# A change to a kernel

A Trainium2 kernel in raw Bass. Each change is traced through the code before it is run; then its result is given, and at the end why.

## The inputs

From the reference program:

~~~python
D_MODEL = 1024
BATCH = 1
SEQ = 256
DEPTH = 2
GRID_W = 64
CTX_LEN = 256
Q_BLOCK = 128
ROPE_BASE = 10000.0
EPS = 1e-6
MLA_HEADS = 8
MLA_NOPE = 64
MLA_ROPE = 32
MLA_QK = MLA_NOPE + MLA_ROPE
MLA_V = 64
MLA_Q_RANK = 384
MLA_KV_RANK = 256
GQA_HEADS = 8
GQA_KV_HEADS = 2
GQA_GROUP = GQA_HEADS // GQA_KV_HEADS
GQA_DIM = 64
FOUR_GROUPS = 4
FOUR_GROUP_DIM = 128
FOUR_WIDTH = FOUR_GROUPS * FOUR_GROUP_DIM
D_FF = 2816
CONV_W = 3
N_BRANCH = 3
KV_COLS = MLA_KV_RANK + MLA_ROPE + 2 * GQA_KV_HEADS * GQA_DIM
Q_COLS = MLA_Q_RANK + GQA_HEADS * GQA_DIM
FOUR_START = KV_COLS + Q_COLS
GATE_START = FOUR_START + FOUR_WIDTH
IN_COLS = GATE_START + N_BRANCH * D_MODEL
A_HEADS = 8
A_HEAD_DIM = 64
A_WIDTH = A_HEADS * A_HEAD_DIM
DILATED_PATTERNS = ((128, 1), (512, 4), (2048, 16))
A_HALF_STEPS = 64
A_BLOCK = 64
REL_BUCKETS = 32
REL_MAX_DISTANCE = 1024
B_HEADS = 4
B_KEY_DIM = 128
B_VAL_DIM = 256
B_K_WIDTH = B_HEADS * B_KEY_DIM
B_V_WIDTH = B_HEADS * B_VAL_DIM
CHUNK = 32
def setup_inputs(seed=0):
    out = dict(first_inputs(seed))
    for name, value in second_inputs(seed + 1).items():
        if name != "x":
            out[name + "_2"] = value
    return out
def setup_inputs(seed=0):
    import zlib
    import numpy as np
    out = dict(_drawn_inputs(seed))
    spreads = {}
    factors = {'ctx': 2.968,
     'b_mod': 3.808,
     'g_norm1': 8.0,
     'g_norm2': 6.056,
     'g_cq': 8.0,
     'g_ckv': 8.0,
     'g_qn_mla': 8.0,
     'g_kn_mla': 8.0,
     'g_qn_gqa': 8.0,
     'g_kn_gqa': 8.0,
     'conv_b': 8.0,
     'gla_gate_up_2': 2.674,
     'gla_gate_bias_2': 7.741,
     'gla_norm_2': 28.764,
     'hgrn_lower_bounds_2': 8.0,
     'hgrn_norm_2': 25.542,
     'rel_bias_2': 8.0}
    for name, (base, spread) in spreads.items():
        noise = np.random.default_rng([zlib.crc32(name.encode()), seed]).standard_normal(out[name].shape)
        drawn = base * np.exp(spread * noise) if base else spread * noise
        out[name] = __import__('jax').numpy.asarray(drawn.astype(out[name].dtype))
    for name, factor in factors.items():
        out[name] = (out[name] * factor).astype(out[name].dtype)
    return out
~~~

## The kernel

This version passes the check below. Parts that the changes do not touch are left out, as marked.

~~~python
from contextlib import ExitStack
import concourse.bass as bass
import numpy as np
from concourse import mybir
F32 = mybir.dt.float32
F32R = mybir.dt.float32r
U32 = mybir.dt.uint32
ALU = mybir.AluOpType
ACT = mybir.ActivationFunctionType
AX = mybir.AxisListType
P = 128
D = 1024
KD = D // P
SEQ = 256
# ... lines 15 to 36 left out
KM = MIX // P
AT_QA, AT_KA, AT_VA, AT_QB, AT_KB, AT_VB = 0, 512, 1024, 1536, 2048, 2560
AT_LR, AT_GATE_AB = 3584, 3616
C_HEADS, C_DIM = 12, 128
C_WIDTH = C_HEADS * C_DIM
GROUP = 2
C_GROUPS = C_HEADS // GROUP
CHUNK = 32
CHUNKS = SEQ // CHUNK
# ... lines 46 to 53 left out
COLS = 256
CHUNK8 = KD * COLS
DOWN_ROWS = (6, 6, 5, 5)
AFTER_DOWN = tuple(COLS * k for k in DOWN_ROWS[1:] + (KD,))
OUT_ROWS = 6
# ... lines 59 to 71 left out
class Units:
# ... lines 73 to 83 left out
    def made_now(self):
        return self.made if self.loop is None else self.loop[0] * self.loop[1] + self.made
# ... lines 86 to 93 left out
    def leave(self, times):
        _, events, per, made, reads = self.loop
# ... lines 96 to 99 left out
class Tally:
# ... lines 101 to 110 left out
    def leave(self, times):
        _, per, n = self.loop
# ... lines 113 to 117 left out
    def next(self, loads=1):
# ... lines 119 to 138 left out
def two_block_kernel(nc, a, out):
    ctx = ExitStack()
    with ctx:
# ... lines 142 to 160 left out
        RAW, SPLIT, ACTS, X = (sum(SIZES[:i]) for i in range(4))
# ... lines 162 to 173 left out
        def view(at, *shape):
            return shaped(rows(P, at, int(np.prod(shape))), shape)
# ... lines 176 to 223 left out
        xT = parts("x_turned", ACTS, KD, SEQ)
        sgT = view(ACTS + 4096, KM, SEQ)
        resets = view(ACTS + 7168, 512)
        ones = view(ACTS + 7680, P)
        tri = nc.alloc_sbuf_tensor_at("tri", [P, 2, P], U32, offset=arena_at + 4 * (ACTS + 7840))
# ... lines 229 to 235 stand in the diff
        qbT, kbT = view(X + 17920, 4, SEQ), view(X + 18944, 4, SEQ)
        vb = view(X + 19968, 2, D)
        gate_ab = view(X + 22016, 2, 4, SEQ)
        lrT = rows(2 * GATE_RANK, X + 24064, SEQ)
        up_sb = shaped(rows(2 * GATE_RANK, X + 16384, 2 * 512), (2, 512))
# ... lines 241 to 248 left out
        c_in = [view(X + 17920 + i * 3072, 6, 512) for i in range(2)]
        C_Q, C_K, C_G, C_V = 0, 1, 3, 5
# ... lines 251 to 256 left out
        gemm_done = sem("gemm_done")
        bank_read = [sem(f"bank_read{i}") for i in range(GEMM_BANKS)]
        dve_done, act_done = sem("dve_done"), sem("act_done")
# ... lines 260 to 275 left out
        d_ready, exps_ready = sem("d_ready"), sem("exps_ready")
# ... lines 277 to 289 left out
        def _(pe):
            u = Units()
            ring = Ring(landed)
            fine = Tally(fine_ready)
# ... lines 294 to 296 left out
            def weights(loads=1):
                s, v = ring.next(loads)
# ... lines 299 to 302 left out
            def split_weights(k, n, loads=1):
                ring.next(loads)
                p = fine.n % PAIRS
                pe.wait_ge(fine_ready, fine.next())
# ... lines 307 to 313 left out
            def end(mm):
                mm.then_inc(gemm_done, 1)
                u.event()
            def evacuated(reads=None):
                for b in range(GEMM_BANKS):
                    if u.reads[b]:
                        pe.wait_ge(bank_read[b], u.reads_now(b) if reads is None else reads[b])
# ... lines 321 to 636 left out
            def features():
                w = split_weights(KD, COLS)
                for j in range(2):
                    feature_product(w, KD, j * P, xT, SEQ)
            def tokens():
                w = split_weights(KD, COLS)
                for t in range(2):
                    token_product(xT, t, w, COLS)
            def scan_scores(d):
                e_run, e_q, e_last, e_k, span2, span3 = decay[d]
                older, newer = (0, 1) if d == 0 else (1, 0)
                tiles = [(h, t) for t in range(2) for h in range(GROUP)]
                seen_next(qe_ready)
                ps = begin()
                for j, (h, t) in enumerate(tiles):
                    c = h * SEQ + t * P
                    nc.tensor.matmul(ps[:, j * P:(j + 1) * P], e_k[:, c:c + P], e_q[:, c:c + P], start=True, stop=True,
                                     skip_group_check=True)
                seen_next(kd_ready)
                seen_next(qd_ready)
                for j, (h, t) in enumerate(tiles):
                    c = h * SEQ + t * P
                    for pair in range(2):
                        sk, tq = [CHUNK * (2 * pair + side) for side in (older, newer)]
                        nc.tensor.matmul(ps[sk:sk + CHUNK, j * P + tq:j * P + tq + CHUNK], e_last[:, c + sk:c + sk + CHUNK],
                                         e_run[:, c + tq:c + tq + CHUNK], start=True, stop=True, skip_group_check=True)
                seen_next(span2_ready)
                for j, (h, t) in enumerate(tiles):
                    c = h * SEQ + t * P
                    sk, tq = 64 * older, 64 * newer
                    mm = nc.tensor.matmul(ps[sk:sk + 64, j * P + tq:j * P + tq + 64], span2[:, c + sk:c + sk + 64],
                                          span2[:, c + tq:c + tq + 64], start=True, stop=True, skip_group_check=True)
                end(mm)
                seen_next(span3_ready)
                ps = begin()
                for h in range(GROUP):
                    sk, tq = [h * SEQ + P * side for side in (older, newer)]
                    mm = nc.tensor.matmul(ps[:, h * P:(h + 1) * P], span3[:, sk:sk + P], span3[:, tq:tq + P], start=True, stop=True)
                end(mm)
                return list(u.reads)
# ... lines 677 to 689 left out
            def scan_norm(V):
# ... lines 691 to 693 left out
                for h in range(GROUP):
# ... lines 695 to 699 left out
            def mixer_out(ys):
                for c in range(D // COLS):
                    for part in range(2):
                        w = split_weights(OUT_ROWS, COLS)
                        if c == 0:
                            seen_next(y_ready, 1 if part else ys - 1)
                        if part == 0:
                            accs = [begin() for _ in range(2)]
                        for t in range(2):
                            mm = token_rows(accs[t][:, 0:COLS], y2T, OUT_ROWS * part, t, w, OUT_ROWS, COLS, part == 0, part == 1)
                            if part == 1:
                                end(mm)
                        if part == 0:
# ... lines 713 to 716 left out
            for _ in range(4):
                features()
            for _ in range(2):
                tokens()
# ... lines 721 to 725 left out
            for _ in range(2):
                features()
            evacuated()
            filled = [0]
            def fill():
                features() if filled[0] < 4 else tokens()
                filled[0] += 1
            def turned_out(i):
                if i % HEADS == HEADS - 1:
                    evacuated()
# ... lines 736 to 741 left out
            for _ in range(2):
                features()
            for grp in range(2):
                for d in range(2):
                    scored = scan_scores(d)
                    if grp == 0:
                        features()
                if grp:
                    scan_norm(B_VAL)
                scan_out(B_VAL, vb[:, :, grp * 512:(grp + 1) * 512], pb[6:8], scored)
            scan_norm(B_VAL)
            mixer_out(2 + 2)
            turn_x(X_UPDATES + 1, X_UPDATES + 2)
# ... lines 755 to 775 stand in the diff
            u = Units()
            ring = Ring(landed)
            coarse = Tally(coarse_ready)
            done = Tally(act_done)
            seen = {s: Tally(s) for s in (x_done, h_ready, raw_ready, ssh_ready, max_done, pT_done, mid_ready, lng_ready,
# ... lines 781 to 787 left out
            def take():
                b = u.bank()
                act.wait_ge(gemm_done, u.event())
                return b, pb[b]
            def skip(n=1):
                for _ in range(n):
                    u.bank()
                    u.event()
            def read(ins, b):
                ins.then_inc(bank_read[b], 1)
            def step(ins):
                ins.then_inc(act_done, 1)
                done.next()
            def settle():
                act.wait_ge(act_done, done.now())
            def evacuated():
                for b in range(GEMM_BANKS):
                    if u.reads[b]:
                        act.wait_ge(bank_read[b], u.reads_now(b))
            def seen_next(s, by=1):
                act.wait_ge(s, seen[s].next(by))
# ... lines 809 to 818 stand in the diff
            def coarse_of(dst):
                b, ps = take()
                n = dst.shape[1] * dst.shape[2]
                nc.scalar.copy(dst, ps[:, 0:n].rearrange("p (k t) -> p k t", k=dst.shape[1])).then_inc(act_coarse, 1)
            mod_chunks = [0]
            def mod_chunk(last=False):
                if mod_chunks[0]:
                    skip()
                if not last:
                    ring.next()
                    skip()
                    mod_chunks[0] += 1
            def sqrt_table():
                step(nc.scalar.activation(small[:, 94:95], eps[:, 0:1], ACT.Sqrt))
            def squares_of_x(nt, updates=None):
                for t in range(nt):
                    if updates:
                        act.wait_ge(x_done, updates - nt + t + 1)
                    step(nc.scalar.activation(squares[:, t * D:(t + 1) * D], x_tok[:, t, :], ACT.Square, accum_out=small[:, t:t + 1]))
            def norm(l, second, nt, updates):
# ... lines 839 to 841 left out
                settle()
                nc.scalar.activation(small[:, 4:4 + nt], small[:, 0:nt], ACT.Sqrt, scale=1.0 / D,
                                     bias=eps[:, 0:1]).then_inc(roots_ready, 1)
                if l == second == 0:
                    split(CHUNK8)
                act.wait_ge(mod_ready, 1 if l == second == 0 else 2)
                before = seen[h_ready].n
                for t in range(nt):
# ... lines 850 to 852 left out
                    for k in range(4):
                        m = nc.scalar.activation(affine[:, t % 2, k, :], ps[:, k * P:(k + 1) * P], ACT.Identity,
                                                 scale=mod_gain[:, l, second, k, t // 2:t // 2 + 1],
                                                 bias=mod_t[:, l, 3 * KD * second + k, t // 2:t // 2 + 1])
                        if k < 3:
                            step(m)
                    read(m, b)
                    act.wait_ge(bank_read[b], u.reads_now(b))
                    settle()
                    nc.scalar.copy(hT[0][:, 0:4, t * P:(t + 1) * P], affine[:, t % 2, 0:4, :]).then_inc(h_coarse, 1)
                    skip()
                    if not second:
                        if t == nt - 1:
                            split(CHUNK8)
                        if t >= 1:
                            copy_out(proj[:, t - 1, 0:COLS], n=COLS)
                if not second:
                    copy_out(proj[:, nt - 1, 0:COLS], n=COLS)
                seen[h_ready].next(nt)
            def project(l):
                full = items_of(l)
                for c in range(COLS, AT_GATE, COLS):
                    n = min(COLS, AT_GATE - c)
                    if c + COLS < AT_GATE:
                        split(KD * min(COLS, AT_GATE - c - COLS))
                    for t in range(4):
                        m = n if t < full else min(n, KV_COLS - c)
                        if m > 0 and t % 2 == 0:
                            copy_out(proj[:, t, c:c + m], n=m)
                        elif m > 0:
                            skip()
            def latents(l):
# ... lines 885 to 899 left out
                for t in range(4):
                    b, ps = take()
                    for k in range(2):
                        mm = nc.scalar.activation(latkv[:, k, t * P:(t + 1) * P], ps[:, k * P:(k + 1) * P], ACT.Identity,
                                                  scale=cols[:, 2 * l, T_CKV + k:T_CKV + k + 1])
# ... lines 905 to 907 left out
            def heads_prep(l):
# ... lines 909 to 912 left out
                def roots_of(which, kind):
                    heads, d = (GQA_HEADS_OF[kind], GQA_DIM) if which else (HEADS, MLA_QK)
                    scale, e = (1.0 / d, 0) if kind == "k" else (1.0, 1 + which)
                    seen_next(ssh_ready)
                    nc.scalar.activation(small[:, 16 + 8 * which:16 + 8 * which + heads], small[:, 8 * which:8 * which + heads],
                                         ACT.Sqrt, scale=scale, bias=eps[:, e:e + 1]).then_inc(rsh_ready, 1)
                def turned_mla(kind, t):
                    for h0 in range(0, HEADS, 4):
                        dst = kT[:, h0:h0 + 4, t * P:(t + 1) * P] if kind == "k" else qT[t][:, 0, h0:h0 + 4, :]
# ... lines 922 to 968 left out
            def heads_loop(heads, p_sb, pT_sb, keys_of, s_in, fill, fills, after):
                made = []
                for i in range(heads + 2):
# ... lines 972 to 980 left out
                    if i >= 2:
# ... lines 982 to 984 left out
                        if i >= 4:
                            act.wait_ge(gemm_done, made[i - 4])
# ... lines 987 to 1026 left out
            def ffn_up(l):
                ns = items_of(l) // 2
                n = items_of(l) * P
                def middle(acc, j, c):
                    b, ps = take()
                    nc.scalar.activation(acc[:, j, 0:n], ps[:, 0:n], ACT.Identity,
                                         scale=cols[:, 2 * l, bass.ds(c + T_TAP1, 1)],
                                         bias=cols[:, 2 * l + 1, bass.ds(c + T_CONVB, 1)]).then_inc(conv_mid, 1)
                    return b, u.reads_now(b)
                def pair(f, used):
# ... lines 1037 to 1039 left out
                    split(CHUNK8)
                    for j, (b, v) in enumerate(taps):
                        act.wait_ge(bank_read[b], v)
                        nc.scalar.activation(conv_a[:, j, 0:n], conv_a[:, j, 0:n], ACT.Silu).then_inc(silu_done, 1)
# ... lines 1044 to 1057 left out
            def ffn_down(l):
                nt = items_of(l)
                with act.Fori(0, D // COLS) as i:
# ... lines 1061 to 1063 left out
                    for part in range(4):
                        split(AFTER_DOWN[part])
                        if part < 3:
                            u.event()
                    skip(nt)
# ... lines 1069 to 1071 left out
            copy_out(cols[:, C_SHEET, 0:2 * KD], n=2 * KD)
            evacuated()
            nc.scalar.activation(sil_c[:, :, :], cols[:, C_SHEET, 0:2 * KD].rearrange("p (s k) -> p k s", s=2),
                                 ACT.Silu).then_inc(silu_ready, 1)
            act.wait_ge(x_loaded, 32)
            squares_of_x(4)
            skip(FIRST_MOD)
            [ring.next() for _ in range(FIRST_MOD)]
            for s in range(C_SHEET):
                copy_out(cols[:, s, 0:SHEET_ROWS[s]], n=SHEET_ROWS[s])
            skip(FIRST_MOD // 2 + 1)
            updates = 0
            for l in range(DEPTH):
# ... lines 1085 to 1090 left out
                if l == 0:
                    mod_chunk(last=True)
                    skip()
                split(SLOT, 3)
# ... lines 1095 to 1098 left out
                norm(l, 1, items_of(l), updates)
                ffn_up(l)
                ffn_down(l)
                updates += 4 * items_of(l)
                seen[y_ready].next(KD)
            def turn_x():
# ... lines 1105 to 1119 stand in the diff
                read(nc.scalar.copy(sT[:, 1, d * GROUP:(d + 1) * GROUP, :],
                                    ps[:, 0:GROUP * P].rearrange("p (h t) -> p h t", h=GROUP)), b)
            exps = [0]
            def exponentials(d, unit):
                run, mid, last, inv = decay[d][0:4]
                seen_next(d_ready, 3)
                n = 5 * exps[0]
# ... lines 1127 to 1133 stand in the diff
                nc.scalar.activation(run, run, ACT.Exp, scale=unit).then_inc(exps_ready, 1)
            def scan_norm(banks, scale):
                seen_next(scan_read)
                act.wait_ge(y_ready, seen[y_ready].n)
                for j, ps in enumerate(banks):
                    step(nc.scalar.activation(osb[:, j * 512:(j + 1) * 512], ps[:, :], ACT.Copy, scale=scale))
                for j, ps in enumerate(banks):
                    m = nc.scalar.activation(osq[:, j * 512:(j + 1) * 512], ps[:, :], ACT.Square, scale=scale)
                    if j < len(banks) - 1:
                        step(m)
                m.then_inc(o_sq, 1)
            def scan_root(V):
                b, ps = take()
                read(nc.scalar.activation(rsd, ps[:, :], ACT.Sqrt, scale=1.0 / V, bias=eps[:, 3:4]), b)
                seen[y_ready].next()
            def mixer_out(following):
                for c in range(D // COLS):
                    if c > 0:
                        split(OUT_ROWS * COLS)
                    u.event()
                    if c < D // COLS - 1:
                        split(OUT_ROWS * COLS)
                    elif following:
                        split(following)
                    skip(2)
# ... lines 1159 to 1164 left out
            split(CHUNK8)
            copy_out(lrT, 2 * GATE_RANK, SEQ)
            for dst in (qaT, kaT):
                for c in range(2):
                    features(ACT.Copy, lambda j: dst[:, 2 * c + j, :])
            for c in range(2):
                tokens(va[:, :, c * COLS:(c + 1) * COLS])
            skip(2 * B_HEADS)
            for d in range(2):
                features(ACT.Silu, lambda j: sgT[:, 2 * d + j, :])
                if d:
                    seen_next(lng_ready)
                evacuated()
                step(nc.scalar.activation(zt.rearrange("p (h t) -> p h t", h=B_HEADS), gate_ab[:, d, :, :], ACT.Abs))
                settle()
                step(nc.scalar.activation(zt, zt, ACT.Exp, scale=-1.0))
                settle()
                nc.scalar.activation(zt, zt, ACT.Ln, bias=1.0).then_inc(abs_ready, 1)
            filled = [0]
            def fill():
                c = filled[0]
                filled[0] += 1
                if c < 2:
                    features(ACT.Copy, lambda j: qbT[:, 2 * c + j, :], scale=B_KEY ** -0.5)
                elif c < 4:
                    features(ACT.Copy, lambda j: kbT[:, 2 * (c - 2) + j, :])
                else:
                    tokens(vb[:, :, (c - 4) * COLS:(c - 3) * COLS])
            def turned_out(i):
                if i % HEADS == HEADS - 1:
                    skip()
            heads_loop(2 * HEADS, pr2, prT2, lambda i: SEQ, s_sb, fill, AB_FILLS, turned_out)
            for c in range(2, 4):
                features(ACT.Silu, lambda j: sgT[:, 2 * c + j, :])
            exponentials(0, 1.0 / 16.0)
            seen[y_ready].next(2)
            for grp in range(2):
                for d in range(2):
                    scan_scores(d)
                    if (grp, d) != (1, 1):
                        exponentials(1 - d, 1.0 / 16.0)
                    if grp == 0:
                        features(ACT.Silu, lambda j: sgT[:, 2 * (4 + d) + j, :], following=OUT_ROWS * COLS if d else CHUNK8)
                if grp == 1:
                    split(OUT_ROWS * COLS)
# ... lines 1210 to 1212 left out
            mixer_out(CHUNK8)
            layer_norm()
            act.wait_ge(lb_diff, 1)
            nc.scalar.activation(lbv[:, 1, :], lbv[:, 0, :], ACT.Sigmoid).then_inc(lb_ready, 1)
            turn_x()
            def input_half(g, which):
                return lambda j: c_in[g % 2][:, which, j * SEQ:(j + 1) * SEQ]
            def log_gates(g):
# ... lines 1221 to 1258 stand in the diff
        def _(dve):
            u = Units()
            done = Tally(dve_done)
            coarse = Tally(coarse_ready)
            slots = [0]
# ... lines 1264 to 1266 left out
            def take():
                b = u.bank()
                dve.wait_ge(gemm_done, u.event())
                return b, pb[b]
            def skip(n=1):
                for _ in range(n):
                    u.bank()
                    u.event()
            def read(ins, b):
                ins.then_inc(bank_read[b], 1)
            def step(ins):
                ins.then_inc(dve_done, 1)
                done.next()
            def settle():
                dve.wait_ge(dve_done, done.now())
            def link(ins):
                step(ins)
                settle()
            def evacuated():
                for b in range(GEMM_BANKS):
                    if u.reads[b]:
                        dve.wait_ge(bank_read[b], u.reads_now(b))
            def seen_next(s, by=1):
                dve.wait_ge(s, seen[s].next(by))
            def copy_out(dst, m=P, n=512):
                b, ps = take()
                read(nc.vector.tensor_copy(dst, ps[0:m, 0:n]), b)
            def fine(size):
                s, p = slots[0] % RING, coarse.n % PAIRS
                slots[0] += 1
                dve.wait_ge(coarse_ready, coarse.next())
                nc.vector.tensor_tensor(w_fi[:, p, 0:size], raw_w[:, s, 0:size], w_co[:, p, 0:size].bitcast(F32),
                                        ALU.subtract).then_inc(fine_ready, 1)
# ... lines 1300 to 1305 left out
            def split_here(parts, src):
                link(nc.vector.tensor_copy(parts[0], src))
# ... lines 1308 to 1311 left out
            def made(unit):
                dve.wait_ge(gemm_done, unit[1])
                return unit[0], pb[unit[0]]
            def mod_out(unit, l, c, n):
                b, ps = made(unit)
# ... lines 1317 to 1320 left out
                link(nc.vector.tensor_reduce(mod_t[:, l, at, :], strips, AX.X, ALU.add))
# ... lines 1322 to 1341 left out
            def norm(l, second, nt):
# ... lines 1343 to 1345 left out
                for t in range(nt):
                    if t >= 2:
                        dve.wait_ge(gemm_done, used[t - 2])
# ... lines 1349 to 1390 left out
            def latents(l):
# ... lines 1392 to 1408 left out
                for t in range(4):
                    if t >= 2:
                        dve.wait_ge(gemm_done, used[t - 2])
# ... lines 1412 to 1425 left out
            def heads_prep(l):
# ... lines 1427 to 1433 left out
                def finish(which, kind, t):
# ... lines 1435 to 1452 left out
                    if t < 2:
                        link(m)
                        half = rope.shape[3]
                        part = out[:, :, d - 2 * half:d].rearrange("p h (f e) -> p h f e", f=2)
# ... lines 1457 to 1476 left out
                chunk = None
                for s, (kind, t) in enumerate(tiles):
# ... lines 1479 to 1493 left out
                    if chunks:
                        mod_chunk(chunks[0])
                        chunk = chunks[1]
# ... lines 1497 to 1542 left out
            def merge(l):
                n = items_of(l) * P
                with dve.Fori(0, KD // 2) as i:
# ... lines 1546 to 1548 left out
                    for f in range(2):
# ... lines 1550 to 1558 left out
                        for br in range(3):
                            b, ps = take()
                            dve.wait_ge(bank_read[sigmoids[br][0]], sigmoids[br][1])
                            dst = tmp[:, br - 1, 0:n] if br else y
# ... lines 1563 to 1571 left out
            def add_to_x(use, t, c, s, b, ps, k):
                gates, pieces = gate_b[use], piece[use]
# ... lines 1574 to 1645 left out
            for j, e in enumerate((EPS, MLA_QK * EPS, GQA_DIM * EPS, LN_EPS)):
                step(nc.vector.memset(eps[:, j:j + 1], e))
            nc.vector.memset(small[:, 95:96], 0.0).then_inc(mid_ready, 1)
            skip()
            for c in range(FIRST_MOD):
                slots[0] += 1
                copy_out(first_rows[:, c * COLS:(c + 1) * COLS], MOD_ROWS, COLS)
            skip(C_SHEET)
            evacuated()
            for c in range(0, FIRST_MOD, 2):
                mod_out(later(), 0, c, 2)
            evacuated()
# ... lines 1658 to 1664 left out
            for l in range(DEPTH):
# ... lines 1666 to 1672 left out
                if l == 0:
                    mod_chunk(last=True)
                    copy_out(gate_rows, 2 * KD)
                    evacuated()
                    for layer, second in ((0, 1), (1, 0)):
                        step(gains(layer, second))
                    gains(1, 1).then_inc(mod_ready, 1)
                fine(SLOT)
# ... lines 1681 to 1690 left out
            step(nc.vector.memset(ones, 1.0))
            link(nc.vector.memset(resets, 1.0))
            step(nc.vector.memset(resets.rearrange("p (c t) -> p c t", t=CHUNK)[:, :, 0:1], 0.0))
# ... lines 1694 to 1697 left out
            def chunk(following=CHUNK8, units=2):
                fine(following)
                skip(units)
            scans = [0]
            def decays(d, g):
                run, mid, last = decay[d][0:3]
                scans[0] += 1
                if d == 0:
                    link(nc.vector.tensor_tensor_scan(run, resets, g, 0.0, ALU.mult, ALU.add))
                else:
                    link(nc.vector.tensor_tensor_scan(run[:, ::-1], resets, g[:, ::-1], 0.0, ALU.mult, ALU.add))
                rv, mv, lv = [v.rearrange("p (c t) -> p c t", t=CHUNK) for v in (run, mid, last)]
                ref, end = (CHUNK // 2 - 1, CHUNK - 1) if d == 0 else (CHUNK // 2, 0)
                shape = [P, GROUP * CHUNKS, CHUNK]
# ... lines 1712 to 1719 stand in the diff
                step(nc.vector.tensor_copy(near[:, :, 0:8:4], total[:, :, 1:6:4]))
                step(nc.vector.tensor_copy(near[:, :, 3:8:4], total[:, :, 2:7:4]))
                settle()
                nc.vector.tensor_tensor(far[:, :, 0:8:7], far[:, :, 1:7:5], total[:, :, 1:7:5], ALU.add).then_inc(d_ready, 1)
            def factors(d, scan, q, k):
                run, mid, last, inv, span2, _ = decay[d]
                dve.wait_ge(exps_ready, 5 * scan + 4)
                step(nc.vector.tensor_tensor(mid, mid, q, ALU.mult))
                nc.vector.tensor_tensor(inv, inv, k, ALU.mult).then_inc(qe_ready, 1)
                near = spans[d][:, 0, :].rearrange("p (a c) -> p a c", c=4)
                for src, half in ((last, d), (run, 1 - d)):
                    seen_next(kd_ready if src is last else qd_ready)
                    o, i = [v.rearrange("p (a c t) -> p a c t", c=4, t=CHUNK)[:, :, 2 * half:2 * half + 2, :] for v in (span2, src)]
                    by = near[:, :, 2 * half:2 * half + 2].rearrange("p a (c o) -> p a c o", o=1).to_broadcast([P, 2 * GROUP, 2, CHUNK])
                    m = nc.vector.tensor_tensor(o, i, by, ALU.mult)
                    if src is last:
                        step(m)
                m.then_inc(span2_ready, 1)
            masked = []
            def scan_scores(d):
                b, ps = take()
                if masked:
                    dve.wait_ge(bank_read[masked[-1][0]], masked[-1][1])
                masked.append((b, u.reads_now(b)))
                mask = tri[:, d, :].rearrange("p (o t) -> p o t", o=1).to_broadcast([P, 2 * GROUP, P])
                read(nc.vector.copy_predicated(sT[:, 0, :, :], mask, ps[:, :].rearrange("p (k t) -> p k t", k=2 * GROUP)), b)
                made(later())
            def roots():
                b = u.bank()
                u.event()
                return b, u.reads_now(b)
            def scan_norm(V, f0, gain0, gates, root):
                nv = V // P
                units = GROUP * nv
                dve.wait_ge(bank_read[root[0]], root[1])
                link(nc.vector.reciprocal(rsd, rsd))
                rb = rsd.rearrange("p (h t) -> p h t", h=GROUP)
                ov = osb[:, 0:units * SEQ].rearrange("p (h v t) -> p h v t", h=GROUP, v=nv)
                for vh in range(nv):
                    step(nc.vector.tensor_tensor(ov[:, :, vh, :], ov[:, :, vh, :], rb, ALU.mult))
                settle()
                for un in range(units):
                    o = osb[:, un * SEQ:(un + 1) * SEQ]
                    step(nc.vector.scalar_tensor_tensor(out=o, in0=o, scalar=cols[:, 4, gain0 + un:gain0 + un + 1],
                                                        in1=gates[:, un, :], op0=ALU.mult, op1=ALU.mult))
                settle()
                split_here([v[:, f0:f0 + units, :] for v in y2T],
                           osb[:, 0:units * SEQ].rearrange("p (f t) -> p f t", f=units)).then_inc(y_ready, 1)
            def mixer_out(following):
                for c in range(D // COLS):
                    if c > 0:
                        fine(OUT_ROWS * COLS)
                    u.event()
                    if c < D // COLS - 1:
                        fine(OUT_ROWS * COLS)
                    elif following:
                        fine(following)
# ... lines 1777 to 1781 left out
                    if c % 2 == 1:
                        evacuated()
                        for t in range(2):
                            at, half = 16 + 12 * t + 6 * (c // 2), slice((c - 1) * COLS, (c + 1) * COLS)
                            step(nc.vector.bn_stats(small[:, at:at + 6], x_tok[:, t, half]))
            def layer_norm(l):
                settle()
                dve.wait_ge(ln_loaded, 32 * (l + 1))
                for t in range(2):
                    nc.vector.bn_aggr(small[:, 72 + 2 * t:74 + 2 * t], small[:, 16 + 12 * t:28 + 12 * t]).then_inc(ln_root, 1)
                    seen_next(roots_ready)
                    link(nc.vector.reciprocal(small[:, 82 + t:83 + t], small[:, 80 + t:81 + t]))
                    xs = x_tok[:, t, :]
                    link(nc.vector.tensor_scalar(xs, xs, small[:, 72 + 2 * t:73 + 2 * t], small[:, 82 + t:83 + t],
                                                 ALU.subtract, ALU.mult))
                    link(nc.vector.tensor_tensor(xs, xs, lnb[:, 0, :], ALU.mult))
                    nc.vector.tensor_tensor(xs, xs, lnb[:, 1, :], ALU.add).then_inc(x_done, 1)
            turn_x()
            chunk(units=1)
            for _ in range(6):
                chunk()
# ... lines 1803 to 1807 left out
            for d in range(2):
                chunk()
# ... lines 1810 to 1814 left out
            def turned_out(i):
                if i % HEADS < HEADS - 1:
                    return
                at = slice(i // HEADS * P, (i // HEADS + 1) * P)
                b, ps = take()
                read(nc.vector.tensor_tensor(ya, ps[:, :].rearrange("p (k t) -> p k t", k=4), sgT[:, 0:4, at], ALU.mult), b)
                dve.wait_ge(bank_read[b], u.reads_now(b))
# ... lines 1822 to 1828 stand in the diff
            for _ in range(2):
                chunk()
            def flat(v):
                return v.rearrange("p h t -> p (h t)")
            def heads_of(v, scan):
                grp = scan // 2
                return flat(v[:, 2 * grp:2 * grp + 2, :])
            def ab_norm(grp, root):
                scan_norm(B_VAL, 4 + 4 * grp, T_GLA + 4 * grp, sgT[:, 4 + 4 * grp:8 + 4 * grp, :], root)
# ... lines 1838 to 1841 left out
            for scan in range(4):
# ... lines 1843 to 1845 left out
                scan_scores(d)
                if scan == 3:
                    fine(OUT_ROWS * COLS)
                    ab_norm(0, roots())
# ... lines 1850 to 1853 left out
                if grp == 0:
                    chunk(OUT_ROWS * COLS if d else CHUNK8)
            root = roots()
            ab_norm(1, root)
            mixer_out(CHUNK8)
# ... lines 1859 to 1862 left out
            link(nc.vector.tensor_scalar(lbv[:, 2, :], lbv[:, 1, :], -1.0, 1.0, ALU.mult, ALU.add))
            turn_x()
            def forget(g):
                c = c_in[g % 2]
                evacuated()
                for d in range(2):
                    for h in range(GROUP):
                        hd, at = GROUP * g + h, slice(h * SEQ, (h + 1) * SEQ)
                        step(nc.vector.tensor_scalar(c[:, C_G + d, at], c[:, C_K + d, at], lbv[:, 2, hd:hd + 1],
                                                     lbv[:, 1, hd:hd + 1], ALU.mult, ALU.add))
                    settle()
                    nc.vector.tensor_scalar(c[:, C_K + d, :], c[:, C_G + d, :], -1.0, 1.0, ALU.mult, ALU.add).then_inc(f_ready, 1)
            def c_decays(g, d):
                dve.wait_ge(gate_ready, 2 * g + d + 1)
                decays(d, c_in[g % 2][:, C_G + d, :])
            def c_factors(g, d):
                factors(d, 4 + 2 * g + d, c_in[g % 2][:, C_Q, :], c_in[g % 2][:, C_K + d, :])
            def c_norm(g, root):
                scan_norm(C_DIM, 2 * g, T_HGRN + 2 * g, sgT[:, 2 * (g % 2):2 * (g % 2) + 2, :], root)
# ... lines 1882 to 1918 stand in the diff
        def _(pool):
            loads = [0]
            def load(dst, src):
                pool.dma_start(dst, src).then_inc(loaded, 16)
                loads[0] += 1
            def rows(sheet, at, ap, n):
                load(sheets[at:at + n, sheet, :], ap.rearrange("(k p) -> k p", p=P))
# ... lines 1926 to 1939 left out
            load(onehot_sb, a["c_onehot"])
            load(rel_sb, a["rel_bias_2"])
            load(lncount_sb, a["c_lncount"])
            load(dft_d[:, :, :], a["c_dft_d"].rearrange("p (s n) -> p s n", s=2))
            load(rope_m[:, :, :, :], a["c_rope_m"].rearrange("(t p) (s n) -> p t s n", p=P, s=2))
            load(rope_g[:, :, :, :], a["c_rope_g"].rearrange("(t p) (s n) -> p t s n", p=P, s=2))
            for l in range(DEPTH):
                for at, name, n in ((0, "g_qn_mla", 96), (96, "g_kn_mla", 96), (192, "g_qn_gqa", 64), (256, "g_kn_gqa", 64)):
                    load(g_rows[:, l, at:at + n], row_bcast(a[name], l * n, n))
            assert loads[0] == OTHER_LOADS, loads
            updates = 0
            heads = 0
            for l in range(DEPTH):
# ... lines 1953 to 1958 left out
                pool.wait_ge(gemm_done, projected[l])
# ... lines 1960 to 1968 left out
                def gates(use):
# ... lines 1970 to 1973 left out
                gates(0)
# ... lines 1975 to 1981 left out
                def fine(f):
                    nc.gpsimd.tensor_tensor(mid(mT_parts[1], f), mid(mT, f), mid(mT_parts[0], f).bitcast(F32),
                                            ALU.subtract).then_inc(m_done, 1)
# ... lines 1985 to 2009 left out
            def scan(d, q, k):
                run, _, last, _, _, span3 = decay[d]
                pool.wait_ge(exps_ready, 5 * n_scans[0] + 2)
                nc.gpsimd.tensor_tensor(last, last, k, ALU.mult).then_inc(kd_ready, 1)
                pool.wait_ge(exps_ready, 5 * n_scans[0] + 5)
                nc.gpsimd.tensor_tensor(run, run, q, ALU.mult).then_inc(qd_ready, 1)
                n_scans[0] += 1
                far = spans[d][:, 1, :].rearrange("p (h c) -> p h c", h=GROUP)
# ... lines 2018 to 2037 left out
        def _(sp):
            n = [0]
            kinds = {"mm": gemm_done, "fine": fine_ready}
            def load(pieces):
                if n[0] >= RING:
                    kind, v = slot_release[n[0] - RING]
                    sp.wait_ge(kinds[kind], v)
                fill(n[0] % RING, pieces)
                n[0] += 1
# ... lines 2047 to 2052 left out
            def stream(times, slots, pieces_of):
                first = n[0]
                for j in range(slots):
                    load(pieces_of(0, j))
# ... lines 2057 to 2063 left out
            def chunks(w, start, end):
                for c in range(start, end, COLS):
                    load([w[:, :, c:min(c + COLS, end)]])
            w_mod = [kview(a["w_mod"][l]) for l in range(DEPTH)]
            chunks(w_mod[0], 0, FIRST_MOD * COLS)
            for l in range(DEPTH):
# ... lines 2070 to 2084 left out
                load([w_o[:, 0:3, 0:COLS], w_o[:, 3:6, 0:COLS], w_o[:, 6:8, 0:COLS]])
# ... lines 2086 to 2088 left out
                for j in range(2):
                    at = times * 2 * COLS + j * D_FF
                    load([w_up[:, :, at:at + COLS]])
                rows = np.cumsum((0,) + DOWN_ROWS).tolist()
                stream(D // COLS, 4, lambda i, j: [w_down[:, rows[j]:rows[j + 1], bass.ds(i * COLS, COLS)]])
            def out_weights(w):
                for c in range(0, D, COLS):
                    for part in range(2):
                        load([w[:, OUT_ROWS * part:OUT_ROWS * (part + 1), c:c + COLS]])
            w_ab = kview(a["w_in_ab_2"][0])
            load([w_ab[:, :, AT_LR:AT_LR + P]])
            chunks(w_ab, AT_QA, AT_QB)
            chunks(w_ab, AT_GATE_AB, AT_GATE_AB + A_WIDTH)
            chunks(w_ab, AT_QB, AT_LR)
# ... lines 2103 to 2112 stand in the diff
    f = np.float32
    tok = np.arange(SEQ)
    ang = 2 * np.pi * np.outer(tok, tok) / SEQ
    norm = 1.0 / np.sqrt(SEQ * P)
    dft_l = np.concatenate([np.cos(ang), np.sin(ang)], 1) * norm
    lane = np.arange(P)
# ... lines 2119 to 2163 left out
~~~

## The check

Each version is built for the chip and then run in the instruction-level simulator with its race detector on. The run must end, and the outputs must be finite and agree with the reference within bounds. A version can fail by a data race, a semaphore race, a deadlock, NaN or inf, wrong values, a read of memory that it has not written, or a refusal by the build. The simulator fills memory that was never written with NaN and refuses most reads of bytes that still belong to an earlier tile.

## Change 1, to the kernel above

~~~diff
--- before.py
+++ after.py
@@ -229,7 +229,8 @@
         y2T = parts("mixed", X, KM, SEQ)
         decay = [[view(X + 6144 + (6 * d + j) * 512, 512) for j in range(6)] for d in range(2)]
         sT = view(X + 12288, 2, 2 * GROUP, P)
-        spans = [view(X + 13312 + d * 2 * GROUP * CHUNKS, 2, GROUP * CHUNKS) for d in range(2)]
+        totals, spans = [[view(X + 13312 + (2 * e + d) * 2 * GROUP * CHUNKS, 2, GROUP * CHUNKS) for d in range(2)]
+                         for e in range(2)]
         osb = view(X + 15360, D)
         osq = view(X + 16384, D)
         rsd = view(X + 17408, 512)
@@ -755,21 +756,24 @@
             for _ in range(3):
                 features()
             tokens()
-            features()
+            for _ in range(3):
+                features()
             for g in range(C_GROUPS):
                 v = c_in[g % 2][:, C_V, :].rearrange("p (t n) -> p t n", t=2)
-                more = g + 1 < C_GROUPS
+                more, gates = g + 1 < C_GROUPS, g + 2 < C_GROUPS
                 for d in range(2):
                     scored = scan_scores(d)
-                    if more:
-                        features()
+                if more:
+                    features()
                 scan_out(C_DIM, v, [pb[6 + g % 2]], scored)
                 if more:
-                    features()
+                    tokens()
                 scan_norm(C_DIM)
                 if more:
-                    tokens()
                     features()
+                if gates:
+                    for _ in range(2):
+                        features()
             mixer_out(C_GROUPS)
         @block.scalar
         def _(act):
@@ -809,10 +813,10 @@
             def copy_out(dst, m=P, n=512):
                 b, ps = take()
                 read(nc.scalar.copy(dst, ps[0:m, 0:n]), b)
-            def split(size, loads=1):
+            def split(size, loads=1, ahead=0):
                 s, v = ring.next(loads)
                 act.wait_ge(landed[s], v)
-                act.wait_ge(gemm_done, u.made_now())
+                act.wait_ge(gemm_done, u.made_now() + ahead)
                 p = coarse.n % PAIRS
                 nc.scalar.copy(w_co[:, p, 0:size], raw_w[:, s, 0:size]).then_inc(coarse_ready, 1)
                 coarse.next()
@@ -1105,15 +1109,19 @@
                 for t in range(2):
                     for half in range(2):
                         coarse_of(xT[0][:, 4 * half:4 * half + 4, t * P:(t + 1) * P])
-            def features(func, dst, scale=1.0, following=CHUNK8):
-                split(following)
+            def features_out(func, dst, scale=1.0):
                 for j in range(2):
                     b, ps = take()
                     read(nc.scalar.activation(dst(j), ps[:, 0:SEQ], func, scale=scale), b)
+            def features(func, dst, scale=1.0, following=CHUNK8):
+                split(following)
+                features_out(func, dst, scale)
+            def tokens_out(dst):
+                for t in range(2):
+                    copy_out(dst[:, t, :], n=COLS)
             def tokens(dst):
                 split(CHUNK8)
-                for t in range(2):
-                    copy_out(dst[:, t, :], n=COLS)
+                tokens_out(dst)
             def scan_scores(d):
                 skip()
                 b, ps = take()
@@ -1127,7 +1135,7 @@
                 exps[0] += 1
                 nc.scalar.activation(inv, mid, ACT.Exp, scale=-unit).then_inc(exps_ready, 1)
                 nc.scalar.activation(last, last, ACT.Exp, scale=unit).then_inc(exps_ready, 1)
-                nc.scalar.activation(spans[d], spans[d], ACT.Exp, scale=unit).then_inc(exps_ready, 1)
+                nc.scalar.activation(spans[d], totals[d], ACT.Exp, scale=unit).then_inc(exps_ready, 1)
                 act.wait_ge(exps_ready, n + 1)
                 nc.scalar.activation(mid, mid, ACT.Exp, scale=unit).then_inc(exps_ready, 1)
                 act.wait_ge(exps_ready, n + 3)
@@ -1221,38 +1229,44 @@
                 for d in range(2):
                     seen_next(f_ready)
                     nc.scalar.activation(c_in[g % 2][:, C_G + d, :], c_in[g % 2][:, C_G + d, :], ACT.Ln).then_inc(gate_ready, 1)
-            def out_gate(g, following=CHUNK8):
-                features(ACT.Silu, lambda j: sgT[:, 2 * (g % 2) + j, :], following=following)
+            def out_gate(g):
+                return lambda j: sgT[:, 2 * (g % 2) + j, :]
             def values(g):
-                tokens(c_in[g % 2][:, C_V, :].rearrange("p (t n) -> p t n", t=2))
+                return c_in[g % 2][:, C_V, :].rearrange("p (t n) -> p t n", t=2)
             for d in range(2):
                 features(ACT.Sigmoid, input_half(0, C_K + d))
             features(ACT.Silu, input_half(0, C_Q))
             log_gates(0)
-            values(0)
-            out_gate(0)
+            tokens(values(0))
             exponentials(0, 1.0)
             exponentials(1, 1.0)
+            features(ACT.Silu, out_gate(0))
+            for d in range(2):
+                features(ACT.Sigmoid, input_half(1, C_K + d))
+            log_gates(1)
             for g in range(C_GROUPS):
-                more = g + 1 < C_GROUPS
-                scan_scores(0)
+                more, gates = g + 1 < C_GROUPS, g + 2 < C_GROUPS
+                for d in range(2):
+                    scan_scores(d)
                 if more:
-                    features(ACT.Sigmoid, input_half(g + 1, C_K))
-                scan_scores(1)
-                if more:
-                    features(ACT.Sigmoid, input_half(g + 1, C_K + 1))
+                    split(CHUNK8)
+                    split(CHUNK8, ahead=2)
+                    features_out(ACT.Silu, input_half(g + 1, C_Q))
+                    exponentials(0, 1.0)
+                    exponentials(1, 1.0)
                 else:
                     split(OUT_ROWS * COLS)
                 scan_norm([pb[6 + g % 2]], C_DIM ** -0.5)
                 if more:
-                    features(ACT.Silu, input_half(g + 1, C_Q))
+                    tokens_out(values(g + 1))
+                    split(CHUNK8 if gates else OUT_ROWS * COLS)
                 scan_root(C_DIM)
                 if more:
-                    values(g + 1)
-                    log_gates(g + 1)
-                    exponentials(0, 1.0)
-                    out_gate(g + 1, CHUNK8 if g + 2 < C_GROUPS else OUT_ROWS * COLS)
-                    exponentials(1, 1.0)
+                    features_out(ACT.Silu, out_gate(g + 1))
+                if gates:
+                    for d in range(2):
+                        features(ACT.Sigmoid, input_half(g + 2, C_K + d))
+                    log_gates(g + 2)
             mixer_out(None)
             layer_norm()
         @block.vector
@@ -1712,8 +1726,7 @@
                 nc.vector.tensor_tensor(lv, rv[:, :, end:end + 1].to_broadcast(shape), rv, ALU.subtract).then_inc(d_ready, 1)
                 nc.vector.tensor_tensor(mv, rv, rv[:, :, ref:ref + 1].to_broadcast(shape), ALU.subtract).then_inc(d_ready, 1)
                 total = rv[:, :, end].rearrange("p (h c) -> p h c", h=GROUP)
-                near, far = [spans[d][:, k, :].rearrange("p (h c) -> p h c", h=GROUP) for k in range(2)]
-                step(nc.vector.memset(spans[d], 0.0))
+                near, far = [totals[d][:, k, :].rearrange("p (h c) -> p h c", h=GROUP) for k in range(2)]
                 settle()
                 step(nc.vector.tensor_tensor(far[:, :, 1:7:5], total[:, :, 2:6:3], total[:, :, 3:5], ALU.add))
                 step(nc.vector.tensor_copy(far[:, :, 2:6:3], total[:, :, 3:5]))
@@ -1822,7 +1835,10 @@
                 split_here([v[:, 0:4, at] for v in y2T], ya).then_inc(y_ready, 1)
             heads_loop(2 * HEADS, lambda i: SEQ, lambda i: oa[:, i // HEADS, i % HEADS * 64:i % HEADS * 64 + 64],
                        lambda i: biasH[:, i // HEADS, i % HEADS, ::-1], chunk, AB_FILLS, turned_out)
-            link(nc.vector.memset(sT[:, 0, :, :], 0.0))
+            step(nc.vector.memset(sT[:, 0, :, :], 0.0))
+            for d in range(2):
+                step(nc.vector.memset(totals[d], 0.0))
+            settle()
             dve.wait_ge(lng_ready, 2)
             dve.wait_ge(tri_loaded, 16)
             settle()
@@ -1882,37 +1898,39 @@
             for _ in range(2):
                 chunk()
             forget(0)
-            for _ in range(3):
-                chunk()
-            evacuated()
+            chunk()
             c_decays(0, 0)
+            chunk()
             c_decays(0, 1)
             c_factors(0, 0)
             c_factors(0, 1)
+            for _ in range(3):
+                chunk()
+            forget(1)
             for g in range(C_GROUPS):
-                more = g + 1 < C_GROUPS
-                scan_scores(0)
+                more, gates = g + 1 < C_GROUPS, g + 2 < C_GROUPS
+                for d in range(2):
+                    scan_scores(d)
                 if more:
-                    chunk()
-                scan_scores(1)
-                if more:
+                    c_decays(g + 1, 0)
                     fine(CHUNK8)
+                    c_decays(g + 1, 1)
                     skip(2)
                     fine(CHUNK8)
-                    forget(g + 1)
+                    evacuated()
+                    c_factors(g + 1, 0)
+                    c_factors(g + 1, 1)
                     skip(2)
                     root = roots()
-                    chunk()
-                    c_decays(g + 1, 0)
-                    c_decays(g + 1, 1)
-                    c_norm(g, root)
-                    evacuated()
-                    chunk(CHUNK8 if g + 2 < C_GROUPS else OUT_ROWS * COLS)
-                    c_factors(g + 1, 0)
-                    c_factors(g + 1, 1)
+                    fine(CHUNK8 if gates else OUT_ROWS * COLS)
                 else:
                     fine(OUT_ROWS * COLS)
-                    c_norm(g, roots())
+                    root = roots()
+                c_norm(g, root)
+                if gates:
+                    for _ in range(2):
+                        chunk()
+                    forget(g + 2)
             mixer_out(None)
             layer_norm(1)
         @block.gpsimd
@@ -2103,10 +2121,13 @@
             chunks(w_ab, AT_GATE_AB + A_WIDTH, AT_GATE_AB + MIX)
             out_weights(kview(a["w_out_ab_2"][0]))
             w_c = kview(a["w_in_c_2"][0])
+            early, late = (1, 2), (0, 3, 4)
+            order = [(part, 0) for part in early]
             for g in range(C_GROUPS):
-                for part in (1, 2, 0, 3, 4):
-                    at = part * C_WIDTH + g * COLS
-                    load([w_c[:, :, at:at + COLS]])
+                order += [(part, g) for part in late] + [(part, g + 1) for part in early if g + 1 < C_GROUPS]
+            for part, g in order:
+                at = part * C_WIDTH + g * COLS
+                load([w_c[:, :, at:at + COLS]])
             out_weights(kview(a["w_out_c_2"][0]))
             assert n[0] == len(slot_release), (n[0], len(slot_release))
 def constants():
~~~

### Trace

1. Hunks in order.
- `totals` and `spans`: four views of 32 words each at X+13312 to X+13440.
- PE: two more `features()` in the prologue, and a new unit order per group.
- ACT `split` gains `ahead`.
- `features_out` and `tokens_out` are split off.
- The Exp into `spans[d]` now reads `totals[d]`.
- The ACT group loop is reordered, with early gates two groups ahead.
- DVE `decays` writes `totals` and loses its memset; one memset of `totals` comes after the heads loop.
- The DVE prologue and group loop are reordered, with an `evacuated()` removed from the prologue.
- SP: the load order for `w_c` changes.

2. Do the new views collide? GROUP*CHUNKS = 16, so each view is 2*16 = 32 words. `totals` is at 13312 and 13344, `spans` at 13376 and 13408, ending at 13440. `sT` is 2*4*128 = 1024 words and ends at 13312; `osb` starts at 15360. Some view lines are left out, but no printed buffer meets these words.

3. Does `totals` keep its zeros? `near` is written at 0,4 and 3,7; `far` at 1,6, then 2,5, then 0,7. These are the same positions every time, and the Exp now puts its result in `spans`, so the rest stays 0 and gives exp(0) = 1. The memsets are `step`s followed by `settle()`. Inside `decays` the scan is `link`ed, so `total` is complete before its reads. Closed.

4. Can `totals[d]` be rewritten while ACT reads it? `factors` on DVE waits `exps_ready` at `5 * scan + 4`, and the Exp of `totals` is the third of the five. The next `decays` on d follows that wait. For the other decay buffers, DVE `scan_scores` ends with `made(later())`, which waits for the span3 product; PE reached that only after `span3_ready`, so Pool's read of `spans` is over too. Both `scan_scores` now precede `c_decays(g + 1, 0)`. That holds.

5. SP order against consumers. `order` is (1,0),(2,0), then (0,0),(3,0),(4,0),(1,1),(2,1), then (0,1),(3,1),(4,1),(1,2),(2,2). ACT consumes Sigmoid twice, Q0, V0, gate0, Sigmoid twice for group 1, then Q1, V1, gate1. It agrees.

6. Removed `evacuated()` in the DVE prologue: is Q0 written before `c_factors(0, 0)`? The wait is `exps_ready` ≥ 5*4+4 = 24. ACT issues those exponentials after `features(ACT.Silu, input_half(0, C_Q))`, and the Trainium skill (PSUM page) calls the ScalarE queue strict FIFO, so the Q0 writes come before the increment. No fault is established here.

7. `split(CHUNK8, ahead=2)` in g=0. The first split makes V1 coarse, the second gate1. The second waits `u.made_now() + 2`, the two Q1 units that PE makes next. DVE supplied Q1's fine part in the last prologue chunk, so PE can finish them. DVE's `fine` for V1 and gate1 follow in the same order. No cycle is visible.

8. Unit counts, which must agree on PE, ACT and DVE, because each engine derives bank and `gemm_done` value from its own `Units`. Prologue: PE runs 3 features, tokens, 3 features = 14. DVE: two chunks before `forget(0)`, then 1+1+3 chunks = 7*2 = 14. ACT: 14. Equal.

9. Group g=0, both `more` and `gates` true.
- PE: two `scan_scores` 4, `features` (Q1) 2, `tokens` (V1) 2, `scan_norm` 1, `features` (gate1) 2, two `features` 4. Total 15.
- ACT: 4, `features_out` 2, `tokens_out` 2, `scan_root` 1, `features_out` (gate1) 2, two `features` 4. Total 15.
- DVE: two `scan_scores` 4, `skip(2)`, `skip(2)`, `roots()` 1, then `fine(CHUNK8 if gates else OUT_ROWS * COLS)` with no skip, then two `chunk()` 4. Total 13.
The removed line was `chunk(CHUNK8 if ...)`, whose body is `fine(following)` and `skip(units)` with units=2. The replacement keeps only the fine part. Is the skip elsewhere? `c_norm(g, root)` calls `scan_norm`, which takes no unit. The DVE tail of the hunk is fully printed, so gate1's two units are not counted.

10. Fine order is still right: V1, gate1, A2, then B2 and Q2 in the chunks, where A and B are parts 1 and 2 of group 2. So only bookkeeping is off: DVE lags by two units from here on.

11. First consequence: `forget(2)` at the end of g=0. It starts with `evacuated()`, which waits `bank_read[b]` at `u.reads_now(b)`. DVE's latest counted units are what it takes for B2's but are really A2's two. B2's reads on their two banks are therefore not waited for. `forget` then reads `c[:, C_K + d, at]` in c_in[0]. For d=0 (A2) the wait covers it. For d=1 the data is B2's Sigmoid, written by ACT in `features(ACT.Sigmoid, input_half(g + 2, C_K + d))`.

12. Does something else order it? The last DVE wait on ACT before this is `fine` for Q2, on `coarse_ready`. ACT makes that copy in `split(following)`, before B2's two activations. Between d=0 and d=1 DVE waits only on `dve_done`. So the d=1 `tensor_scalar` reads c_in[0][C_K+1] with nothing ordering it after ACT's write of those bytes. PE's B2 product may still be running then. The read is of old finite data or races with the write, and DVE's own write-back to C_K+1 is also unordered with the Sigmoid.

13. Further along, g=1 `scan_scores(0)` on DVE takes a bank and `gemm_done` value two units early: it would read B2's bank instead of the scores, with a wrong `bank_read` increment. That can give wrong masks or a stalled PE later, but it follows step 11 in DVE order.

14. Ranking: the unordered DVE access in `forget(2)` comes first and is unordered on every schedule. The wrong bank reads, a semaphore mix on `bank_read` and a possible hang come after. The race detector should report a data race between ACT's Sigmoid and DVE's `tensor_scalar` on c_in[0]. The forecast is a failure by data race.

Verdict before the run: it fails with a data race (chance of passing: 3 in 100).

### Result

The version failed with a data race.

~~~text
RaceCondition: Single-core race (core 0)
READ(region3) without proper synchronization with prior op WRITE(region3) which is Activation instruction #1045, but this READ is only synchronized with Activation instructions through #1044.
Prior Instruction I-12681 : ACT Activation wait:S[gemm_done]>=796 out=[dt.float32@region3_set+18944:[[24576, 128], [1, 256]]] in=[dt.float32@bank1_set:[[512, 128], [1, 256]], 0, 1, 0] func=ActivationFunctionType.Sigmoid  update:S[bank_read1]++1
Current Instruction I-16308 : DVE TensorScalarPtr out=[dt.float32@region3_set+19968:[[24576, 128], [1, 256]]] in=[dt.float32@region3_set+18944:[[24576, 128], [1, 256]], dt.float32@lbv_set+28:[[36, 128], [1, 1]], dt.float32@lbv_set+16:[[36, 128], [1, 1]]] op0=AluOpType.mult reverse0=False op1=AluOpType.add reverse1=False apply_transpose=False is_tensor_scalar_addr=False is_scalar_tensor_tensor=False is_tensor_tensor_scan=False negate_second_output=False  update:S[dve_done]++1
~~~

## Trying a fix

Steps 9 and 11 found it: gate1's two units go uncounted on DVE. The message's +18944 is C_K+1 of `c_in[0]`, +19968 its C_G+1; `lbv` offsets 28 and 16 give hd 4, so `forget(2)`, d=1. The gate's `fine` must again count two units.

~~~diff
--- before.py
+++ after.py
@@ -1923,5 +1923,5 @@
                     skip(2)
                     root = roots()
-                    fine(CHUNK8 if gates else OUT_ROWS * COLS)
+                    chunk(CHUNK8 if gates else OUT_ROWS * COLS)
                 else:
                     fine(OUT_ROWS * COLS)
~~~

`chunk` issues the same `fine` and adds `skip(2)` after `roots()`, where PE makes the gate's units. PE, ACT and DVE then count 15 units for groups 0 to 3, 11 for group 4 and 5 for group 5, so `evacuated()` in `forget` covers both Sigmoids. No wait or fine order changes. The remaining risk is a fault in later groups or the final mixer that this early stop hid; the printed waits show none. Chance of passing: 90 in 100.

The patched version passed the check.

The run confirms that the race is gone with the counts level again; the patched version was not run on a chip. "The gate's `fine` must again count two units" is loose about the line: by step 10 that `fine` serves A2, and gate1's came before it. The patch cures the fault and gives up nothing of the change. A `skip(2)` directly beneath `root = roots()` in the `more` branch would do the same.

## Why change 1 failed

The deciding rule comes from the code: each engine's `Units` must advance alike, since banks and wait values derive from it. The kernel before the change was protected by the skip inside `chunk` together with the later `evacuated()`. A chip could give wrong values: the Trainium skill's architecture page calls engines parallel and unsynchronised access to the same memory a real hazard.

The trace in hindsight. The forecast was right. Step 9 decided it; steps 11 and 12 carry it to the very pair the message names.

Step 12 is false in "The last DVE wait on ACT before this is `fine` for Q2": the `bank_read` waits of `evacuated()` come later on DVE, though they reach no further than A2's reads, which ACT issues earlier than the Q2 copy.

Step 10 is false in "DVE lags by two units from here on": every group with `more` drops two units, so the lag would grow by two per group, to ten after group 4. The failure needs only the first two.

The units of PE's `scan_norm`, `feature_product` and `token_product` and of DVE's `later()`, in step 9 and in the fix, and the Pool side of step 4 rest on left-out lines; `roots()` and `scan_root`, each one unit, support the first. The later bank misreads of step 13 were not reached in the failing run, and in the patched version they do not arise, because its counts agree. The patched version also keeps the prologue without that `evacuated()`, so the simulator accepts step 6's order.

To carry over. When a change moves, adds or drops a call that advances a per-engine counter, for instance by putting `fine` in place of `chunk`, recount the units in order on PE, ACT and DVE, because the banks and the `gemm_done` and `bank_read` values that each engine uses later derive from that count.
